# A change to a kernel

A Trainium2 kernel in raw Bass. Each change is traced through the code before it is run; then its result is given, and at the end why.

## The inputs

From the reference program:

~~~python
D_MODEL = 1024
BATCH = 1
SEQ = 256
DEPTH = 1
A_HEAD_DIM = 64
A_HEADS = D_MODEL // A_HEAD_DIM
A_GROUP_SIZE = 4
A_KV_HEADS = A_HEADS // A_GROUP_SIZE
A_WIDTH = A_HEADS * A_HEAD_DIM
A_KV_WIDTH = A_KV_HEADS * A_HEAD_DIM
CMP_BLOCK = 32
CMP_STRIDE = 16
SEL_BLOCK = 64
N_SELECT = 16
WINDOW = 512
Q_BLOCK = 128
FORCE_SCORE = 1.0e4
POOL_WINDOWS = (2, 4, 8, 16)
B_WIDTH = D_MODEL
POOL_GROUP = B_WIDTH // len(POOL_WINDOWS)
HG_EXPAND = 128
C_WIDTH = D_MODEL
HG_HEADS = C_WIDTH // HG_EXPAND
HG_VDIM = C_WIDTH // HG_HEADS
HG_CHUNK = 64
N_BRANCH = 3
BRANCH_WIDTH = D_MODEL
NORM_EPS = 1e-6
SPLIT_SIZES = (
    A_WIDTH,
    A_KV_WIDTH, A_KV_WIDTH,
    A_KV_WIDTH, A_KV_WIDTH,
    A_KV_WIDTH, A_KV_WIDTH,
    3 * A_HEADS,
    A_WIDTH,
    B_WIDTH, B_WIDTH,
    C_WIDTH, C_WIDTH, C_WIDTH, C_WIDTH,
    N_BRANCH * D_MODEL,
)
SPLIT_POINTS = tuple(int(v) for v in np.cumsum(SPLIT_SIZES)[:-1])
N_IN = int(sum(SPLIT_SIZES))
_drawn_inputs = setup_inputs
def setup_inputs(seed: int = 0) -> dict:
    key = jax.random.key(seed)
    ks = jax.random.split(key, 14)
    def nrm(k, shape, s):
        return jax.random.normal(k, shape, jnp.float32) * s
    return {
        'x': nrm(ks[0], (BATCH, SEQ, D_MODEL), 1.0),
        'pre_norm': 1.0 + nrm(ks[1], (DEPTH, D_MODEL), 0.05),
        'w_in': nrm(ks[2], (DEPTH, D_MODEL, N_IN), D_MODEL ** -0.5),
        'cmp_pe_k': nrm(ks[3], (DEPTH, CMP_BLOCK, A_HEAD_DIM), 0.1),
        'cmp_pe_v': nrm(ks[4], (DEPTH, CMP_BLOCK, A_HEAD_DIM), 0.1),
        'cmp_w_k': nrm(ks[5], (DEPTH, CMP_BLOCK, A_HEAD_DIM, A_HEAD_DIM), (CMP_BLOCK * A_HEAD_DIM) ** -0.5),
        'cmp_w_v': nrm(ks[6], (DEPTH, CMP_BLOCK, A_HEAD_DIM, A_HEAD_DIM), (CMP_BLOCK * A_HEAD_DIM) ** -0.5),
        'pool_w': nrm(ks[7], (DEPTH, len(POOL_WINDOWS), POOL_GROUP, POOL_GROUP), POOL_GROUP ** -0.5),
        'pool_scale': 1.0 + nrm(ks[8], (DEPTH, B_WIDTH), 0.1),
        'hgrn_lb_logits': nrm(ks[9], (DEPTH, C_WIDTH), 1.0),
        'hgrn_norm': 1.0 + nrm(ks[10], (DEPTH, C_WIDTH), 0.05),
        'w_branch': nrm(ks[11], (DEPTH, N_BRANCH, BRANCH_WIDTH, D_MODEL), BRANCH_WIDTH ** -0.5),
        'w_out': nrm(ks[12], (DEPTH, D_MODEL, D_MODEL), D_MODEL ** -0.5),
        'post_norm': 1.0 + nrm(ks[13], (DEPTH, D_MODEL), 0.05),
    }
def setup_inputs(seed=0):
    import zlib
    import numpy as np
    out = dict(_drawn_inputs(seed))
    spreads = {}
    factors = {}
    for name, (base, spread) in spreads.items():
        noise = np.random.default_rng([zlib.crc32(name.encode()), seed]).standard_normal(out[name].shape)
        drawn = base * np.exp(spread * noise) if base else spread * noise
        out[name] = __import__('jax').numpy.asarray(drawn.astype(out[name].dtype))
    for name, factor in factors.items():
        out[name] = (out[name] * factor).astype(out[name].dtype)
    return out
~~~

## The kernel

This version passes the check below. Parts that the changes do not touch are left out, as marked.

~~~python
from contextlib import ExitStack
import concourse.bass as bass
from concourse import mybir
F32 = mybir.dt.float32
F32R = mybir.dt.float32r
BF16 = mybir.dt.bfloat16
ALU = mybir.AluOpType
ACT = mybir.ActivationFunctionType
AX_X = mybir.AxisListType.X
P = 128
D = 1024
T = 256
KC = D // P
TT = T // P
SLAB = 256
HEADS, HEAD, GROUPS = 16, 64, 4
HPG = HEADS // GROUPS
CB, CS = 32, 16
NCMP = (T - CB) // CS + 1
SCALE = HEAD ** -0.5
HG = 8
EPS = 1e-6
WINDOWS = (2, 4, 8, 16)
LEVELS = (128, 64, 32, 16, 8, 4, 2, 1)
C_Q, C_KC, C_VC, C_KS, C_VS, C_KW, C_VW = 0, 1024, 1280, 1536, 1792, 2048, 2304
C_GATE, C_ASILU, C_BV, C_BSILU = 2560, 2608, 3632, 4656
C_HQ, C_HF, C_HI, C_CSILU, C_MERGE = 5680, 6704, 7728, 8752, 9776
GATES = 3 * HEADS
K_MASK, K_ID, K_ONE = 0, 448, 576
K_CMASK, K_VALID, K_COUNT = 704, 734, 736
K_ROWS, K_ALL = 800, 804
K_CAUSAL = K_ALL
K_SEL = K_CAUSAL + P
K_COLS = K_SEL + GROUPS * P
V_PRE, V_LB, V_HN, V_PS, V_PEK, V_PEV = 0, 8, 16, 24, 32, 64
V_ALL = 96
# ... lines 37 to 51 left out
SLABS = plan_slabs()
NS = len(SLABS)
FIRST_A, FIRST_B = 4, 5
LAST = NS - 5
WHERE = {(s[0], s[1]) + tuple(s[4:]): i for i, s in enumerate(SLABS)}
TOKEN_MAJOR = ("hv", "vs", "vw", "out")
BY_ACT = ("f", "gate", "bv", "q", "ks", "kw", "silu", "merge", "out")
BY_DVE = ("hq", "hv", "kc", "vc", "ks", "kw", "vs", "vw", "q", "silu", "branch", "out")
ACT_READS = [sum(x[0] in BY_ACT for x in SLABS[:i + 1]) for i in range(NS)]
DVE_READS = [sum(x[0] in BY_DVE for x in SLABS[:i + 1]) for i in range(NS)]
U0 = 9
CK, CV, CX, SC, TURN = 27, 28, 29, 31, 34
H0 = 32
G0 = 36
NU = HG * TT
def trunk(nc, x, small, consts, w_in, cmp_w, pool_w, w_branch, w_out, post_norm, out):
    ctx = ExitStack()
    with ctx:
        def sb(name, shape, dt=F32):
            return ctx.enter_context(nc.sbuf_tensor(name, shape, dt))
        def sem(name):
            return ctx.enter_context(nc.semaphore(name))
        ps = ctx.enter_context(nc.psum_tensor("ps", [P, 8, 512], F32))
        ps_flat = ps[:].rearrange("p a b -> p (a b)")
        W = sb("W", [P, 3, KC, SLAB])
        WH = sb("WH", [P, 3, KC, SLAB], F32R)
        WL = sb("WL", [P, 2, KC, SLAB], F32R)
# ... lines 79 to 82 left out
        with nc.sbuf_tensor("QS1", [P, 8, T], F32R) as QS1, nc.sbuf_tensor("skip", [P, 4, 2048], F32), \
                nc.sbuf_tensor("QS0", [P, 8, T], F32R) as QS0, nc.sbuf_tensor("KS", [P, 2, GROUPS, 2, T], F32R) as KS:
            pass
        R = sb("R", [P, 8, 2048])
        OC = sb("OC", [P, HG, T])
        PM = sb("PM", [P, 2, 640])
        PT1 = sb("PT1", [P, 768])
        CP = sb("CP", [P, 2048])
        BR = sb("BR", [P, 2, 512])
        VV = sb("VV", [P, 2, TT, SLAB])
        CVD = sb("CVD", [P, 4, GROUPS * HEAD])
        CKS = sb("CKS", [P, 2, GROUPS, 16], F32R)
        TG = sb("TG", [P, 2, 512])
        K = sb("K", [P, K_ALL])
        V = sb("V", [P, V_ALL])
        IB = sb("IB", [P, P], BF16)
        MB = sb("MB", [P, P], BF16)
        GL = sb("GL", [P, T])
        GT = sb("GT", [P, TT, GATES])
        st = sb("st", [P, 176])
        HK = R[:, 0, :].rearrange("p (h t) -> p h t", h=HG)
        HA = R[:, 1, :].rearrange("p (h t) -> p h t", h=HG)
        HQ = R[:, 2, :].rearrange("p (h t) -> p h t", h=HG)
        HV = R[:, 3, :].rearrange("p (i n) -> p i n", i=TT)
        QK = [R[:, 4 + 2 * b:6 + 2 * b, :].rearrange("p a (l h t) -> p (a l) h t", h=2, t=T) for b in range(2)]
# ... lines 108 to 110 left out
        QS = [QS0, QS1]
        BV = HA
        PP = R[:, 2, 0:1536].rearrange("p (a n) -> p a n", a=2)
        M = R[:, 3, :].rearrange("p (c t) -> p c t", c=KC)
        WC = R[:, 4, :].rearrange("p (a j e) -> p a j e", a=2, e=HEAD)
        SEL = R[:, 3, 0:GROUPS * P]
        OA = R[:, 4, :].rearrange("p (c t) -> p c t", c=KC)
        PW = OC[:].rearrange("p h t -> p (h t)").rearrange("p (g k n) -> p g k n", g=4, k=2)
        MX = BV
        WA = R[:, 3, 1024:1536].rearrange("p (c t) -> p c t", c=2)
        WB = R[:, 3, 1536:2048].rearrange("p (c t) -> p c t", c=2)
        XR = R[:, 0, :].rearrange("p (i n) -> p i n", i=TT)
        POST = R[:, 1, 0:D]
        Y = R[:, 4, :].rearrange("p (i n) -> p i n", i=TT)
        OUT = R[:, 6, :].rearrange("p (i n) -> p i n", i=TT)
        SQ = TG[:, 0, 0:T]
        LR = TG[:, 0, T:2 * T]
        RS = TG[:, 1, 0:T]
        PTS = [PM[:].rearrange("p a b -> p (a b)")[:, 0:768], PT1[:]]
        U = PM[:].rearrange("p a b -> p (a b)")[:, 768:1280]
        cpe = CP[:, 0:1920].rearrange("p (v j g c) -> p v j g c", v=2, g=GROUPS, c=NCMP)
        CSB = R[0:GROUPS * NCMP, 2, 1536:1536 + HEAD]
        SM = CP[:, 1024:1504].rearrange("p (i h c) -> p i h c", i=TT, h=HEADS)
        PC = CP[:, 0:1024].rearrange("p (i h c) -> p i h c", i=TT, h=HEADS)
        PCT = CP[:, 1024:2048].rearrange("p (g t) -> p g t", g=GROUPS)
        ident = K[:, K_ID:K_ID + P]
        ones = K[:, K_ONE:K_ONE + P]
        st_x, st_r = st[:, 0:2], st[:, 2:4]
        st_lb = st[:, 8:48].rearrange("p (a h) -> p a h", a=5)
        st_hn, st_ps = st[:, 48:56], st[:, 56:64]
        st_eps = st[:, 64:65]
# ... lines 142 to 144 left out
        st_mx, st_cs = st[:, 90:122], st[:, 122:154]
# ... lines 146 to 157 left out
        s_hp, s_hpv, s_hss = sem("hg_scores"), sem("hg_values"), sem("hg_squares")
        s_cpe = sem("cmp_pe")
# ... lines 160 to 163 left out
        s_ln, s_hexp, s_hsq, s_hrs = sem("hg_ln"), sem("hg_exp"), sem("hg_sq"), sem("hg_rstd")
        s_cexp, s_exp, s_apt, s_aoa = sem("cmp_exp"), sem("at_exp"), sem("at_pt_act"), sem("at_out")
# ... lines 166 to 170 left out
        s_hoc, s_hn = sem("hg_out"), sem("hg_normed")
        s_ckh, s_ck, s_cv, s_csm, s_cpc, s_pct = sem("ck_hi"), sem("ck_lo"), sem("cv_out"), sem("cmp_sm"), sem("cmp_probs"), sem("pct_dve")
        s_cvd, s_nb, s_aw, s_apv2 = sem("cvd_out"), sem("at_max"), sem("at_weight"), sem("at_pt_dve")
        s_br = sem("branch_out")
        s_px, s_gg = sem("pool_out"), sem("gates_done")
# ... lines 176 to 178 left out
        def slab_source(s):
            kind, n, w, col = SLABS[s][:4]
            src = {"in": w_in[0], "out": w_out[0]}.get(w)
            if src is None:
                src = w_branch[0, w]
            width = GATES if kind == "gate" else SLAB
            return src[:, col:col + width].rearrange("(k p) n -> p k n", p=P), width
        def width(s):
            return GATES if SLABS[s][0] == "gate" else SLAB
        def bank(s):
            return ps[:, s % 2, :]
        def head(h):
            return h // 2, h % 2, h // HPG
        def queries(h, i):
            return QS[h // 8][:, h % 8, P * i:P * i + P]
        def last_rows(i):
            return ps[:, (NS - 1) % 2 if i == 0 else 2, 0:SLAB]
        ck_out = ps[0:64, 5, 0:GROUPS * NCMP].rearrange("p (g c) -> p g c", g=GROUPS)
        def query_halves(s):
            n = SLABS[s][1]
            q = QS[n // 2][:].rearrange("p (m e) t -> p m e t", e=2)[:, 2 * (n % 2):2 * (n % 2) + 2]
            b = bank(s).rearrange("p (m t) -> p m t", m=2)
            return [(b[64 * e:64 * e + 64], q[64 * e:64 * e + 64, :, e], q[64 - 64 * e:128 - 64 * e, :, e])
                    for e in range(2)]
        def key_halves(s, part):
            a = 0 if SLABS[s][0] == "ks" else 1
            k = KS[:, part, :, a].rearrange("p (m e) t -> p m e t", e=2)
            b = bank(s).rearrange("p (m t) -> p m t", m=2)
            return [(b[64 * e:64 * e + 64], k[64 * e:64 * e + 64, :, e], k[64 - 64 * e:128 - 64 * e, :, e])
                    for e in range(2)]
# ... lines 209 to 211 left out
            def load_slab(s):
                if s >= 3:
                    sp.wait_ge(s_lo, s - 2)
                if s == 3:
                    sp.wait_ge(s_lo0p, 1)
                src, n = slab_source(s)
                sp.dma_start(W[:, s % 3, :, 0:n], src).then_inc(s_land[s % 3], 16)
# ... lines 219 to 255 left out
        def _(pool):
            chain = [0]
            def link(ins):
                chain[0] += 1
                ins.then_inc(s_pc, 1)
                pool.wait_ge(s_pc, chain[0])
# ... lines 262 to 282 left out
            def pool_group(g):
# ... lines 284 to 298 left out
                link(pool.tensor_tensor(dst[:, :, 0:w], cur[:, :, 0:w], cnt.to_broadcast((P, 2, w)), ALU.mult))
                pool.tensor_tensor(src, dst, src, ALU.subtract).then_inc(s_pool, 1)
            def scale_head(h):
                pool.wait_ge(s_aw, h + 1)
                w = st_w[:, h % 2]
                pp = PP[:, h % 2]
                for j in range(2):
                    pool.tensor_scalar(pp[:, 256 * j:256 * j + 256], pp[:, 256 * j:256 * j + 256],
                                       w[:, j:j + 1], None, ALU.mult)
                for j in range(2):
                    last = pool.tensor_scalar(pp[:, 512 + 128 * j:640 + 128 * j], pp[:, 512 + 128 * j:640 + 128 * j],
                                              w[:, 2 + j:3 + j], None, ALU.mult)
                last.then_inc(s_scl, 1)
            def add_merged(b, n):
                k = 4 * (2 - b) + n
                pool.wait_ge(s_read_v, DVE_READS[WHERE[("branch", n, b)]])
                m = M[:, 2 * n:2 * n + 2, :].rearrange("p c t -> p (c t)")
                if b < 2:
                    pool.wait_ge(s_madd, k - 3)
                    pool.tensor_tensor(m, m, U, ALU.add).then_inc(s_madd, 1)
                else:
                    pool.tensor_copy(m, U).then_inc(s_madd, 1)
# ... lines 321 to 328 left out
        def _(act):
            chain = [0]
            def link(ins):
                chain[0] += 1
                ins.then_inc(s_ac, 1)
                act.wait_ge(s_ac, chain[0])
            def hi(s):
                act.wait_ge(s_land[s % 3], 16 * (s // 3 + 1))
                if s >= 3:
                    act.wait_ge(s_prod, s - 2)
                n = width(s)
                act.activation(WH[:, s % 3, :, 0:n], W[:, s % 3, :, 0:n], ACT.Copy).then_inc(s_hi, 1)
            def mix(s):
                if s == U0 - 5:
                    for p in range(4):
                        act.wait_ge(s_fk, p + 1)
                        f = OC[:, 2 * p:2 * p + 2, :]
                        act.activation(f, f, ACT.Ln).then_inc(s_ln, 1)
                for p in range(4):
                    if s == U0 - 3 + 4 * p:
# ... lines 349 to 352 left out
                        act.activation(q[:, 0, :, 0:P], q[:, 0, :, 0:P], ACT.Exp)
                        act.activation(q[:, 1:8].rearrange("p l h t -> p (l h t)"),
                                       q[:, 1:8].rearrange("p l h t -> p (l h t)"), ACT.Exp).then_inc(s_hexp, 1)
                for h in range(HG):
                    if s == U0 + 2 + 2 * h:
                        act.wait_ge(s_hoc, h + 1)
                        act.activation(SQ, OC[:, h, :], ACT.Square).then_inc(s_hsq, 1)
                    if s == U0 + 3 + 2 * h:
                        act.wait_ge(s_hss, h + 1)
                        if h:
                            act.wait_ge(s_hn, h)
                        link(act.activation(LR, ps[:, 7, 0:T], ACT.Ln, scale=1.0 / P, bias=st_eps))
                        act.activation(RS, LR, ACT.Exp, scale=-0.5).then_inc(s_hrs, 1)
                if s == CK:
                    act.wait_ge(s_cpe, 1)
                    for half in range(2):
                        last = act.activation(CKS[64 * half:64 * half + 64, 0, :, 0:NCMP], ck_out, ACT.Copy)
                    last.then_inc(s_ckh, 1)
                if s == TURN:
                    act.wait_ge(s_cpe, 5)
                    act.activation(PCT[:, 0:2].rearrange("p g t -> p (g t)"), ps[:, 6, :],
                                   ACT.Copy).then_inc(s_pct_a, 1)
                h = s - H0 - 2
                if 0 <= h < HEADS:
                    act.wait_ge(s_at, h + 1)
                    if h >= 2:
                        act.wait_ge(s_apv, h // 2)
                    act.activation(PTS[h % 2][:, 0:512], ps[:, 4, :], ACT.Copy).then_inc(s_apt, 1)
                h = s - H0 - 3
                if 0 <= h < HEADS and h % 2:
                    act.wait_ge(s_apv, h // 2 + 1)
                    act.activation(OA[:, h // 2, :], ps[:, 6, 0:T], ACT.Copy, scale=0.5).then_inc(s_aoa, 1)
                h = s - H0
                if 0 <= h < HEADS:
# ... lines 387 to 398 left out
                if s == SC + 1:
                    act.wait_ge(s_csm, 1)
                    sm = SM.rearrange("p i h c -> p (i h c)")
                    act.activation(sm, sm, ACT.Exp).then_inc(s_cexp, 1)
                if s >= 1 and SLABS[s - 1][0] == "silu":
                    n, b = SLABS[s - 1][1], SLABS[s - 1][4]
# ... lines 405 to 408 left out
                    act.activation(bH[:, 2 * n:2 * n + 2, :].rearrange("p c t -> p (c t)"), BR[:, k % 2, :],
                                   ACT.Copy).then_inc(s_bhi, 1)
                if s == LAST:
                    for n in range(3):
                        merged_hi(n)
            def merged_hi(n):
                act.wait_ge(s_mfin, n + 1)
                act.wait_ge(s_prod, WHERE[("merge", 3, 0)] + 1)
                act.activation(hH[:, 2 * n:2 * n + 2, :].rearrange("p c t -> p (c t)"),
                               M[:, 2 * n:2 * n + 2, :].rearrange("p c t -> p (c t)"),
                               ACT.Copy, scale=0.5).then_inc(s_mhi, 1)
            def read(s):
                kind, n = SLABS[s][:2]
# ... lines 422 to 427 left out
                elif kind == "gate":
                    act.activation(GL[0:GATES, :], bank(s)[0:GATES, 0:T], ACT.Tanh, scale=0.5).then_inc(s_read_a, 1)
                elif kind == "bv":
                    act.wait_ge(s_sub, 4)
                    act.activation(BV[:, 2 * n:2 * n + 2, :].rearrange("p c t -> p (c t)"), bank(s),
                                   ACT.Copy).then_inc(s_read_a, 1)
                elif kind == "q":
                    if n < 2:
# ... lines 436 to 447 left out
                elif kind in ("silu", "merge"):
                    if s == WHERE[("silu", 0, 2)]:
                        act.wait_ge(s_hn, HG)
                    if s >= WHERE[("silu", 2, 2)]:
                        act.wait_ge(s_read_v, DVE_READS[s - 1] - (0 if SLABS[s - 1][0] == "branch" else 1))
                    act.activation(TG[:, tslot(s), :], bank(s), ACT.Tanh, scale=0.5).then_inc(s_read_a, 1)
                else:
                    if n:
# ... lines 456 to 461 left out
                    last.then_inc(s_read_a, 1)
            act.dma_start(K[:, K_ID:K_CMASK], consts[:, K_ID:K_CMASK]).then_inc(s_small, 16)
            act.dma_start(V[:], small).then_inc(s_small, 16)
            act.wait_ge(s_init, 1)
            act.activation(st_q[:, 0:1], st_eps, ACT.Sqrt)
            for i in range(TT):
                act.wait_ge(s_x[i], 16)
                link(act.activation(sq[:, i, :], xin[:, i, :], ACT.Square, accum_out=st_x[:, i:i + 1]))
                act.activation(st_t[:, i:i + 1], st_x[:, i:i + 1], ACT.Sqrt, scale=1.0 / D,
                               bias=st_eps).then_inc(s_hx, 1)
            act.wait_ge(s_first, 16)
            act.activation(WH[:, 0, 0:FIRST_A, :], W[:, 0, 0:FIRST_A, :], ACT.Copy).then_inc(s_hi0a, 1)
            act.wait_ge(s_small, 32)
            for c in range(KC):
                act.wait_ge(s_xt, c // 2 + 1)
                act.activation(hH[:, c, :], ps[:, 2 + c // 2, 256 * (c % 2):256 * (c % 2) + 256], ACT.Copy,
                               scale=V[:, V_PRE + c:V_PRE + c + 1]).then_inc(s_hx, 1)
            hi(1)
            act.wait_ge(s_lbd, 1)
            act.activation(st_lb[:, 1], st_lb[:, 0], ACT.Exp).then_inc(s_lbe, 1)
            hi(2)
            for s in range(NS - 1):
# ... lines 484 to 490 left out
            for i in range(TT):
                act.wait_ge(s_last, i + 1)
                act.activation(PP[:, i, 0:256], last_rows(i), ACT.Square, accum_out=st_o[:, i, 3:4]).then_inc(s_osq, 1)
                act.wait_ge(s_fin_ss, i + 1)
                act.activation(st_q[:, i:i + 1], st_t[:, i:i + 1], ACT.Sqrt, scale=1.0 / D,
                               bias=st_eps).then_inc(s_root, 1)
        @block.vector
        def _(dve):
            chain = [0]
            def link(ins):
                chain[0] += 1
                ins.then_inc(s_dc, 1)
                dve.wait_ge(s_dc, chain[0])
            def lo(s):
                dve.wait_ge(s_hi, s)
                if s >= 2:
                    dve.wait_ge(s_prod, s - 1)
                n = width(s)
                dve.tensor_tensor(WL[:, s % 2, :, 0:n], W[:, s % 3, :, 0:n], WH[:, s % 3, :, 0:n],
                                  ALU.subtract).then_inc(s_lo, 1)
            def forget(p):
                dve.wait_ge(s_read_a, ACT_READS[WHERE[("f", p)]])
                for h in range(2 * p, 2 * p + 2):
                    last = dve.tensor_scalar(OC[:, h, :], OC[:, h, :], st_lb[:, 4, h:h + 1], st_lb[:, 3, h:h + 1],
                                             ALU.mult, ALU.add)
                link(last)
                link(dve.tensor_scalar(HK[:, 2 * p:2 * p + 2, :], OC[:, 2 * p:2 * p + 2, :], -1.0, 1.0,
                                       ALU.mult, ALU.add))
                dve.tensor_scalar(OC[:, 2 * p:2 * p + 2, :], OC[:, 2 * p:2 * p + 2, :], 1e-18, None,
                                  ALU.max).then_inc(s_fk, 1)
            def mix(s):
                if 1 <= s <= 4:
# ... lines 523 to 529 left out
                                                          OC[:, h, i * P:(i + 1) * P], 0.0, ALU.mult, ALU.add)
                    last.then_inc(s_scan, 1)
                for h in range(HG):
                    if s == U0 + 2 + 2 * h:
                        dve.wait_ge(s_hpv, 2 * h + 2)
                        dve.tensor_copy(OC[:, h, :], ps[:, 6, 0:T]).then_inc(s_hoc, 1)
                    if s == U0 + 3 + 2 * h:
                        dve.wait_ge(s_hrs, h + 1)
                        dve.scalar_tensor_tensor(out=OC[:, h, :], in0=OC[:, h, :], scalar=st_hn[:, h:h + 1], in1=RS,
                                                 op0=ALU.mult, op1=ALU.mult).then_inc(s_hn, 1)
                for h in range(HG):
                    if s == U0 - 2 + 2 * h:
                        dve.wait_ge(s_hexp, h // 2 + 1)
                        for i, b in enumerate(LEVELS):
                            ev = QK[h // 2 % 2][:, i, h % 2].rearrange("p (n w) -> p n w", w=2 * b)
# ... lines 545 to 550 left out
                if s == CK:
                    dve.wait_ge(s_ckh, 1)
                    for half in range(2):
                        last = dve.tensor_tensor(CKS[64 * half:64 * half + 64, 1, :, 0:NCMP], ck_out,
                                                 CKS[0:64, 0, :, 0:NCMP], ALU.subtract)
                    last.then_inc(s_ck, 1)
                if s == CV:
                    dve.wait_ge(s_cpe, 2)
                    dve.tensor_copy(CSB, ps[0:GROUPS * NCMP, 6, 0:HEAD]).then_inc(s_cv, 1)
                if s == CX:
                    link(dve.memset(PC.rearrange("p i h c -> p (i h c)"), 0.0))
                    dve.wait_ge(s_gt, 1)
                    dve.tensor_scalar(GT[:], ps[:, 4, 0:TT * GATES].rearrange("p (i n) -> p i n", i=TT), 1.0, 0.5,
                                      ALU.add, ALU.mult).then_inc(s_gg, 1)
                    dve.wait_ge(s_cpe, 3)
                    for i in range(4):
                        last = dve.tensor_scalar(CVD[:, i, :], ps[:, 6, 0:256], K[:, K_ROWS + i:K_ROWS + i + 1], None,
                                                 ALU.mult)
                    last.then_inc(s_cvd, 1)
                if s == SC + 1:
                    dve.wait_ge(s_cpe, 4)
                    for i in range(TT):
                        sc = ps[:, 7 - i, :].rearrange("p (h b c) -> p b h c", b=2, c=16)
                        cm = K[:, K_CMASK + 15 * i:K_CMASK + 15 * i + 15].rearrange("p (a c) -> p a c", a=1)
                        last = dve.scalar_tensor_tensor(out=SM[:, i], in0=sc[:, 0, :, 0:NCMP], scalar=SCALE,
                                                        in1=cm.to_broadcast((P, HEADS, NCMP)),
                                                        op0=ALU.mult, op1=ALU.add)
                    link(last)
                    for i in range(TT):
                        sc = ps[:, 7 - i, :].rearrange("p (h b c) -> p b h c", b=2, c=16)
                        last = dve.scalar_tensor_tensor(out=SM[:, i], in0=sc[:, 1, :, 0:NCMP], scalar=SCALE,
                                                        in1=SM[:, i], op0=ALU.mult, op1=ALU.add)
                    link(last)
                    smf = SM.rearrange("p i h c -> p (i h) c")
                    link(dve.tensor_reduce(st_mx, smf, AX_X, ALU.max))
                    mxv = st_mx.rearrange("p (h c) -> p h c", c=1)
                    dve.tensor_tensor(smf, smf, mxv.to_broadcast((P, 32, NCMP)), ALU.subtract).then_inc(s_csm, 1)
                if s == SC + 2:
                    dve.wait_ge(s_cexp, 1)
                    dve.wait_ge(s_gg, 1)
                    smf = SM.rearrange("p i h c -> p (i h) c")
                    link(dve.tensor_reduce(st_cs, smf, AX_X, ALU.add))
                    link(dve.tensor_scalar(st_cs, st_cs, 1e-30, None, ALU.max))
                    link(dve.reciprocal(st_cs, st_cs))
                    for i in range(TT):
                        gv = GT[:, i, :].rearrange("p (h j) -> p h j", j=3)[:, :, 0]
                        last = dve.scalar_tensor_tensor(out=st_mx[:, 16 * i:16 * i + 16],
                                                        in0=st_cs[:, 16 * i:16 * i + 16],
                                                        scalar=K[:, K_VALID + i:K_VALID + i + 1], in1=gv,
                                                        op0=ALU.mult, op1=ALU.mult)
                    link(last)
                    mxv = st_mx.rearrange("p (h c) -> p h c", c=1)
                    dve.tensor_tensor(PC.rearrange("p i h c -> p (i h) c")[:, :, 0:NCMP], smf,
                                      mxv.to_broadcast((P, 32, NCMP)), ALU.mult).then_inc(s_cpc, 1)
                if s == TURN:
                    dve.wait_ge(s_cpe, 5)
                    dve.tensor_copy(PCT[:, 2:4].rearrange("p g t -> p (g t)"), ps[:, 7, :]).then_inc(s_pct, 1)
                g = s - G0
                if 0 <= g < 4:
                    dve.wait_ge(s_pmix, g + 1)
# ... lines 611 to 614 left out
                if s >= 1 and SLABS[s - 1][0] == "silu":
# ... lines 616 to 618 left out
                    dve.tensor_tensor(bL[:, 2 * n:2 * n + 2, :].rearrange("p c t -> p (c t)"), BR[:, k % 2, :],
                                      bH[:, 2 * n:2 * n + 2, :].rearrange("p c t -> p (c t)"),
                                      ALU.subtract).then_inc(s_blo, 1)
                if s == LAST:
                    for n in range(3):
                        merged_lo(n)
            def merged_lo(n):
                dve.wait_ge(s_mhi, n + 1)
                dve.scalar_tensor_tensor(out=hL[:, 2 * n:2 * n + 2, :].rearrange("p c t -> p (c t)"),
                                         in0=M[:, 2 * n:2 * n + 2, :].rearrange("p c t -> p (c t)"), scalar=0.5,
                                         in1=hH[:, 2 * n:2 * n + 2, :].rearrange("p c t -> p (c t)"),
                                         op0=ALU.mult, op1=ALU.subtract).then_inc(s_mlo, 1)
            def early(s):
                u = s - U0
# ... lines 633 to 656 left out
                if 0 <= h < HEADS:
                    dve.wait_ge(s_as, h + 1)
                    dve.tensor_reduce(st_t4[:, 0:2], ps[:, 2, :].rearrange("p (a k) -> p a k", a=2), AX_X, ALU.max)
                    link(dve.tensor_reduce(st_t4[:, 2:4], ps[:, 3, 0:256].rearrange("p (a k) -> p a k", a=2),
                                           AX_X, ALU.max))
                    dve.tensor_scalar(st_nb[:, h % 2], st_t4, -SCALE, None, ALU.mult).then_inc(s_nb, 1)
            def late(s):
                h = s - H0
                if 0 <= h < HEADS:
                    dve.wait_ge(s_exp, h + 1)
                    if h >= 2:
                        dve.wait_ge(s_scl, h - 1)
                    w = st_w[:, h % 2]
                    link(dve.tensor_scalar(w, st_sum[:, h % 2], 1e-30, None, ALU.max))
                    link(dve.reciprocal(w, w))
                    dve.tensor_tensor(w[:, 0:2], w[:, 0:2], GT[:, 1, 3 * h + 1:3 * h + 3], ALU.mult)
                    dve.tensor_tensor(w[:, 2:4], w[:, 2:4], GT[:, 0, 3 * h + 1:3 * h + 3], ALU.mult)\
                        .then_inc(s_aw, 1)
            def read(s):
# ... lines 676 to 708 left out
                elif kind == "silu":
# ... lines 710 to 717 left out
                    if br == 0:
                        dve.wait_ge(s_aoa, HG)
                    if br == 1:
                        dve.wait_ge(s_px, 4)
# ... lines 722 to 725 left out
                elif kind == "branch":
# ... lines 727 to 734 left out
                    if br == 0:
                        dve.wait_ge(s_read_v, DVE_READS[s])
                        m = M[:, 2 * n:2 * n + 2, :].rearrange("p c t -> p (c t)")
                        dve.tensor_tensor(m, m, U, ALU.add).then_inc(s_mfin, 1)
                    return
                elif kind == "out":
# ... lines 741 to 744 left out
                last.then_inc(s_read_v, 1)
            dve.memset(st_eps, EPS).then_inc(s_init, 1)
            dve.memset(CKS[:, :, :, NCMP:16].bitcast(F32), 0.0)
            for i, n in ((0, D), (1, D // 2), (1, D)):
# ... lines 749 to 751 left out
                part = xin[:, i, (D // 2 if i and n == D else 0):n]
                dve.tensor_scalar(part, part, st_r[:, i:i + 1], None, ALU.mult).then_inc(s_xn, 1)
            dve.wait_ge(s_hi0a, 1)
            dve.tensor_tensor(WL[:, 0, 0:FIRST_A, :], W[:, 0, 0:FIRST_A, :], WH[:, 0, 0:FIRST_A, :],
# ... lines 756 to 804 left out
        def _(pe):
            def compressed_scores(i, h):
                o = ps[:, 7 - i, 32 * h:32 * h + 32].rearrange("p (b c) -> p b c", b=2)
                return pe.matmul(o, queries(h, i), CKS[:, :, h // HPG, :], start=(h == 0), stop=(h == HEADS - 1))
            def product(s):
# ... lines 810 to 829 left out
                for c, k in order:
# ... lines 831 to 845 left out
                    for j, (l, r) in enumerate(pairs):
                        mm = pe.matmul(o, l, r, start=(k == 0 and j == 0 and not (split and c)),
                                       stop=(k == KC - 1 and j == 2 and not (split and not c)))
                        if small:
                            i, h = small.pop(0)
                            last = compressed_scores(i, h)
                            if not small:
                                last.then_inc(s_cpe, 1)
                    if s == NS - 1 and k == KC - 1:
                        mm.then_inc(s_last, 1)
                if s < NS - 1:
                    mm.then_inc(s_prod, 1)
            def hg_scores(u):
                h, i = u // 2, u % 2
                p, hp = h // 2, h % 2
                if i == 0:
                    pe.wait_ge(s_hmul, h + 1)
                if u >= 2:
                    pe.wait_ge(s_hmask, u - 1)
                b0 = 2 + 2 * (u % 2)
                q = QK[p % 2]
                for lv in range(1, 8):
                    b = LEVELS[lv]
                    t = q[:, lv, hp, P * i:P * i + P]
                    up = t.rearrange("p (n w) -> p n w", w=2 * b)[:, :, b:2 * b]
                    if lv == 1:
                        pe.matmul(ps[0:b, b0, 0:64], t[:, 0:b], up, start=True, stop=True)
                    else:
                        pe.matmul(ps[:, b0, 64 * (lv - 1):64 * lv], t, up, start=(lv == 2), stop=(lv == 7))
                mm = pe.matmul(ps[:, b0 + 1, 0:P], ones, HQ[:, h, P * i:P * i + P], start=True, stop=(i == 0))
                if i:
                    mm = pe.matmul(ps[:, b0 + 1, P:2 * P], q[:, 0, hp, 0:P], q[:, 0, hp, P:T], start=False, stop=True)
                mm.then_inc(s_hp, 1)
            def hg_values(u):
                h, i = u // 2, u % 2
                pe.wait_ge(s_hmask, u + 1)
                pe.wait_ge(s_read_v, DVE_READS[WHERE[("hv", h // 2)]])
                if h and i == 0:
                    pe.wait_ge(s_hoc, h)
                o = ps[:, 6, P * i:P * i + P]
                v = HV[:, i, P * h:P * h + P]
                pm = PM[:, u % 2]
                mm = pe.matmul(o, v, pm[:, 0:P], start=True, stop=(i == 0))
                if i:
                    mm = pe.matmul(o, HV[:, 0, P * h:P * h + P], pm[:, P:2 * P], start=False, stop=True)
                mm.then_inc(s_hpv, 1)
            def compress(a):
                pe.wait_ge(s_cw, 32)
                pe.wait_ge(s_read_v, DVE_READS[WHERE[("vc", 0)]])
                if a:
                    pe.wait_ge(s_hoc, HG)
                for j in range(CB // 2):
                    rows = cpe[:, a, j].rearrange("p g c -> p (g c)")
# ... lines 899 to 901 left out
                    else:
                        mm = pe.matmul(ps[0:HEAD, 5, 0:GROUPS * NCMP], WC[:, a, j, :], rows,
                                       start=(j == 0), stop=(j == CB // 2 - 1))
                mm.then_inc(s_cpe, 1)
            def mix(s):
                if 0 <= s - U0 < NU:
                    hg_scores(s - U0)
                if 0 <= s - U0 - 1 < NU:
                    hg_values(s - U0 - 1)
                for h in range(HG):
                    if s == U0 + 3 + 2 * h:
                        pe.wait_ge(s_hsq, h + 1)
                        if h:
                            pe.wait_ge(s_hrs, h)
                        pe.matmul(ps[:, 7, 0:T], ones, SQ, start=True, stop=True).then_inc(s_hss, 1)
                if s == CK:
                    pe.wait_ge(s_read_a, ACT_READS[WHERE[("gate", 0)]])
                    for i in range(TT):
                        mm = pe.transpose(ps[:, 4, GATES * i:GATES * i + GATES], GL[0:GATES, P * i:P * i + P],
                                          ident[0:GATES, 0:GATES])
                    mm.then_inc(s_gt, 1)
# ... lines 923 to 925 left out
                if s == CX:
                    pe.wait_ge(s_cv, 1)
                    pe.wait_ge(s_sel, 16)
                    for g in range(GROUPS):
                        mm = pe.matmul(ps[:, 6, HEAD * g:HEAD * g + HEAD], SEL[0:GROUPS * NCMP, P * g:P * g + P],
                                       CSB, start=(g == 0), stop=(g == GROUPS - 1))
                    mm.then_inc(s_cpe, 1)
                if s == TURN:
                    pe.wait_ge(s_cpc, 1)
                    pe.wait_ge(s_cvd, 1)
                    for g in range(GROUPS):
                        for i in range(TT):
                            mm = pe.transpose(ps[:, 6 + g // 2, 256 * (g % 2) + P * i:256 * (g % 2) + P * i + P],
                                              PC[:, i, 4 * g:4 * g + 4, :].rearrange("p h c -> p (h c)"), ident)
                    mm.then_inc(s_cpe, 1)
                if 0 <= s - H0 - 3 < HEADS and (s - H0 - 3) % 2:
                    at_values((s - H0 - 3) // 2)
# ... lines 943 to 959 left out
            def at_scores(h):
# ... lines 961 to 974 left out
                pe.matmul(ps[:, 3, 0:256].rearrange("p (a k) -> p a k", a=2), IB[:], mask,
                          start=False, stop=True).then_inc(s_as, 1)
            def at_turn(h):
                pe.wait_ge(s_scl, h + 1)
                if h:
                    pe.wait_ge(s_apt, h)
                    pe.wait_ge(s_apv2, h)
                pp = PP[:, h % 2]
                o = ps_flat[:, 512 * 4:512 * 4 + 768]
                for a in range(2):
                    pe.transpose(o[:, 384 * a:384 * a + 128], pp[:, 512 + 128 * a:640 + 128 * a], ident)
                    pe.transpose(o[:, 384 * a + 128:384 * a + 256], pp[:, 256 * a:256 * a + 128], ident)
                    mm = pe.transpose(o[:, 384 * a + 256:384 * a + 384], pp[:, 256 * a + 128:256 * a + 256], ident)
                mm.then_inc(s_at, 1)
# ... lines 989 to 996 left out
                def steps(h):
                    g = h // HPG
                    d = slice(HEAD * g, HEAD * g + HEAD)
                    pt = PTS[h % 2]
                    out = [(0, CVD[:, h % HPG, d], PCT[:, g, :])]
                    for a in range(2):
                        out += [(0, VV[:, a, 0, d], pt[:, 384 * a:384 * a + 256]),
                                (P, VV[:, a, 1, d], pt[:, 384 * a + 256:384 * a + 384])]
                    return out
# ... lines 1006 to 1039 left out
def mixing(s):
    return U0 <= s < U0 + NU or H0 <= s < H0 + HEADS
def tslot(s):
    return s % 2
# ... lines 1044 to 1067 left out
def kernel(x, pre_norm, w_in, cmp_pe_k, cmp_pe_v, cmp_w_k, cmp_w_v, pool_w, pool_scale,
# ... lines 1069 to 1072 left out
    def by_partition(v):
        return np.asarray(v).reshape(KC, P).T
    def twice(pe):
        t = np.asarray(pe)[0].T
        return np.concatenate([t, t], axis=0)
# ... lines 1078 to 1088 left out
    args = [nc.dram_tensor(n, a.shape, mybir.dt.from_np(a.dtype), kind="ExternalInput").ap()
            for n, a in arrays.items()]
    out = nc.dram_tensor("out", (1, T, D), F32, kind="ExternalOutput").ap()
# ... lines 1092 to 1095 left out
~~~

## The check

Each version is built for the chip and then run in the instruction-level simulator with its race detector on. The run must end, and the outputs must be finite and agree with the reference within bounds. A version can fail by a data race, a semaphore race, a deadlock, NaN or inf, wrong values, a read of memory that it has not written, or a refusal by the build. The simulator fills memory that was never written with NaN and refuses most reads of bytes that still belong to an earlier tile. The race detector takes semaphore waits and drains, with what follows from them, as order. Queue order serves between TensorE's matmuls and transposes, except in the row-tile case below; on another engine it does not order a compute instruction's write after an earlier compute instruction's read, whatever the distance. It also counts as data races, when nothing orders them, two engines on one PSUM bank and 32-partition quadrant, reads included; two matmuls from different row tiles of one tiling mode into one bank and quadrant; and two Pool instructions in which different Q7 cores both read or both write the same 16 partitions, the cores being counted from each operand's start partition. A wait on an engine's compute instruction covers its earlier compute instructions. Most reads of SBUF or PSUM bytes last written under another tensor's name are refused, padding included.

## Change 1, to the kernel above

~~~diff
--- before.py
+++ after.py
@@ -123,9 +123,8 @@
         POST = R[:, 1, 0:D]
         Y = R[:, 4, :].rearrange("p (i n) -> p i n", i=TT)
         OUT = R[:, 6, :].rearrange("p (i n) -> p i n", i=TT)
-        SQ = TG[:, 0, 0:T]
-        LR = TG[:, 0, T:2 * T]
-        RS = TG[:, 1, 0:T]
+        SQ = TG[:, 0, :].rearrange("p (e t) -> p e t", e=2)
+        RS = TG[:, 1, :].rearrange("p (e t) -> p e t", e=2)
         PTS = [PM[:].rearrange("p a b -> p (a b)")[:, 0:768], PT1[:]]
         U = PM[:].rearrange("p a b -> p (a b)")[:, 768:1280]
         cpe = CP[:, 0:1920].rearrange("p (v j g c) -> p v j g c", v=2, g=GROUPS, c=NCMP)
@@ -356,18 +355,15 @@
                 for h in range(HG):
                     if s == U0 + 2 + 2 * h:
                         act.wait_ge(s_hoc, h + 1)
-                        act.activation(SQ, OC[:, h, :], ACT.Square).then_inc(s_hsq, 1)
-                    if s == U0 + 3 + 2 * h:
-                        act.wait_ge(s_hss, h + 1)
-                        if h:
-                            act.wait_ge(s_hn, h)
-                        link(act.activation(LR, ps[:, 7, 0:T], ACT.Ln, scale=1.0 / P, bias=st_eps))
-                        act.activation(RS, LR, ACT.Exp, scale=-0.5).then_inc(s_hrs, 1)
-                if s == CK:
-                    act.wait_ge(s_cpe, 1)
-                    for half in range(2):
-                        last = act.activation(CKS[64 * half:64 * half + 64, 0, :, 0:NCMP], ck_out, ACT.Copy)
-                    last.then_inc(s_ckh, 1)
+                        act.activation(SQ[:, h % 2], OC[:, h, :], ACT.Square).then_inc(s_hsq, 1)
+                for p in range(HG // 2):
+                    if s == U0 + 5 + 4 * p:
+                        act.wait_ge(s_hss, p + 1)
+                        if p:
+                            act.wait_ge(s_hn, 2 * p)
+                        rs = RS.rearrange("p e t -> p (e t)")
+                        link(act.activation(rs, ps[:, 7, :], ACT.Ln, scale=1.0 / P, bias=st_eps))
+                        act.activation(rs, rs, ACT.Exp, scale=-0.5).then_inc(s_hrs, 1)
                 if s == TURN:
                     act.wait_ge(s_cpe, 5)
                     act.activation(PCT[:, 0:2].rearrange("p g t -> p (g t)"), ps[:, 6, :],
@@ -533,9 +529,9 @@
                     if s == U0 + 2 + 2 * h:
                         dve.wait_ge(s_hpv, 2 * h + 2)
                         dve.tensor_copy(OC[:, h, :], ps[:, 6, 0:T]).then_inc(s_hoc, 1)
-                    if s == U0 + 3 + 2 * h:
-                        dve.wait_ge(s_hrs, h + 1)
-                        dve.scalar_tensor_tensor(out=OC[:, h, :], in0=OC[:, h, :], scalar=st_hn[:, h:h + 1], in1=RS,
+                    if s == U0 + 5 + 4 * (h // 2):
+                        dve.wait_ge(s_hrs, h // 2 + 1)
+                        dve.scalar_tensor_tensor(out=OC[:, h, :], in0=OC[:, h, :], scalar=st_hn[:, h:h + 1], in1=RS[:, h % 2],
                                                  op0=ALU.mult, op1=ALU.mult).then_inc(s_hn, 1)
                 for h in range(HG):
                     if s == U0 - 2 + 2 * h:
@@ -567,41 +563,6 @@
                         last = dve.tensor_scalar(CVD[:, i, :], ps[:, 6, 0:256], K[:, K_ROWS + i:K_ROWS + i + 1], None,
                                                  ALU.mult)
                     last.then_inc(s_cvd, 1)
-                if s == SC + 1:
-                    dve.wait_ge(s_cpe, 4)
-                    for i in range(TT):
-                        sc = ps[:, 7 - i, :].rearrange("p (h b c) -> p b h c", b=2, c=16)
-                        cm = K[:, K_CMASK + 15 * i:K_CMASK + 15 * i + 15].rearrange("p (a c) -> p a c", a=1)
-                        last = dve.scalar_tensor_tensor(out=SM[:, i], in0=sc[:, 0, :, 0:NCMP], scalar=SCALE,
-                                                        in1=cm.to_broadcast((P, HEADS, NCMP)),
-                                                        op0=ALU.mult, op1=ALU.add)
-                    link(last)
-                    for i in range(TT):
-                        sc = ps[:, 7 - i, :].rearrange("p (h b c) -> p b h c", b=2, c=16)
-                        last = dve.scalar_tensor_tensor(out=SM[:, i], in0=sc[:, 1, :, 0:NCMP], scalar=SCALE,
-                                                        in1=SM[:, i], op0=ALU.mult, op1=ALU.add)
-                    link(last)
-                    smf = SM.rearrange("p i h c -> p (i h) c")
-                    link(dve.tensor_reduce(st_mx, smf, AX_X, ALU.max))
-                    mxv = st_mx.rearrange("p (h c) -> p h c", c=1)
-                    dve.tensor_tensor(smf, smf, mxv.to_broadcast((P, 32, NCMP)), ALU.subtract).then_inc(s_csm, 1)
-                if s == SC + 2:
-                    dve.wait_ge(s_cexp, 1)
-                    dve.wait_ge(s_gg, 1)
-                    smf = SM.rearrange("p i h c -> p (i h) c")
-                    link(dve.tensor_reduce(st_cs, smf, AX_X, ALU.add))
-                    link(dve.tensor_scalar(st_cs, st_cs, 1e-30, None, ALU.max))
-                    link(dve.reciprocal(st_cs, st_cs))
-                    for i in range(TT):
-                        gv = GT[:, i, :].rearrange("p (h j) -> p h j", j=3)[:, :, 0]
-                        last = dve.scalar_tensor_tensor(out=st_mx[:, 16 * i:16 * i + 16],
-                                                        in0=st_cs[:, 16 * i:16 * i + 16],
-                                                        scalar=K[:, K_VALID + i:K_VALID + i + 1], in1=gv,
-                                                        op0=ALU.mult, op1=ALU.mult)
-                    link(last)
-                    mxv = st_mx.rearrange("p (h c) -> p h c", c=1)
-                    dve.tensor_tensor(PC.rearrange("p i h c -> p (i h) c")[:, :, 0:NCMP], smf,
-                                      mxv.to_broadcast((P, 32, NCMP)), ALU.mult).then_inc(s_cpc, 1)
                 if s == TURN:
                     dve.wait_ge(s_cpe, 5)
                     dve.tensor_copy(PCT[:, 2:4].rearrange("p g t -> p (g t)"), ps[:, 7, :]).then_inc(s_pct, 1)
@@ -660,6 +621,41 @@
                     link(dve.tensor_reduce(st_t4[:, 2:4], ps[:, 3, 0:256].rearrange("p (a k) -> p a k", a=2),
                                            AX_X, ALU.max))
                     dve.tensor_scalar(st_nb[:, h % 2], st_t4, -SCALE, None, ALU.mult).then_inc(s_nb, 1)
+                if s == SC + 1:
+                    dve.wait_ge(s_cpe, 4)
+                    for i in range(TT):
+                        sc = ps[:, 7 - i, :].rearrange("p (h b c) -> p b h c", b=2, c=16)
+                        cm = K[:, K_CMASK + 15 * i:K_CMASK + 15 * i + 15].rearrange("p (a c) -> p a c", a=1)
+                        last = dve.scalar_tensor_tensor(out=SM[:, i], in0=sc[:, 0, :, 0:NCMP], scalar=SCALE,
+                                                        in1=cm.to_broadcast((P, HEADS, NCMP)),
+                                                        op0=ALU.mult, op1=ALU.add)
+                    link(last)
+                    for i in range(TT):
+                        sc = ps[:, 7 - i, :].rearrange("p (h b c) -> p b h c", b=2, c=16)
+                        last = dve.scalar_tensor_tensor(out=SM[:, i], in0=sc[:, 1, :, 0:NCMP], scalar=SCALE,
+                                                        in1=SM[:, i], op0=ALU.mult, op1=ALU.add)
+                    link(last)
+                    smf = SM.rearrange("p i h c -> p (i h) c")
+                    link(dve.tensor_reduce(st_mx, smf, AX_X, ALU.max))
+                    mxv = st_mx.rearrange("p (h c) -> p h c", c=1)
+                    dve.tensor_tensor(smf, smf, mxv.to_broadcast((P, 32, NCMP)), ALU.subtract).then_inc(s_csm, 1)
+                if s == SC + 2:
+                    dve.wait_ge(s_cexp, 1)
+                    dve.wait_ge(s_gg, 1)
+                    smf = SM.rearrange("p i h c -> p (i h) c")
+                    link(dve.tensor_reduce(st_cs, smf, AX_X, ALU.add))
+                    link(dve.tensor_scalar(st_cs, st_cs, 1e-30, None, ALU.max))
+                    link(dve.reciprocal(st_cs, st_cs))
+                    for i in range(TT):
+                        gv = GT[:, i, :].rearrange("p (h j) -> p h j", j=3)[:, :, 0]
+                        last = dve.scalar_tensor_tensor(out=st_mx[:, 16 * i:16 * i + 16],
+                                                        in0=st_cs[:, 16 * i:16 * i + 16],
+                                                        scalar=K[:, K_VALID + i:K_VALID + i + 1], in1=gv,
+                                                        op0=ALU.mult, op1=ALU.mult)
+                    link(last)
+                    mxv = st_mx.rearrange("p (h c) -> p h c", c=1)
+                    dve.tensor_tensor(PC.rearrange("p i h c -> p (i h) c")[:, :, 0:NCMP], smf,
+                                      mxv.to_broadcast((P, 32, NCMP)), ALU.mult).then_inc(s_cpc, 1)
             def late(s):
                 h = s - H0
                 if 0 <= h < HEADS:
@@ -908,12 +904,13 @@
                     hg_scores(s - U0)
                 if 0 <= s - U0 - 1 < NU:
                     hg_values(s - U0 - 1)
-                for h in range(HG):
-                    if s == U0 + 3 + 2 * h:
-                        pe.wait_ge(s_hsq, h + 1)
-                        if h:
-                            pe.wait_ge(s_hrs, h)
-                        pe.matmul(ps[:, 7, 0:T], ones, SQ, start=True, stop=True).then_inc(s_hss, 1)
+                for p in range(HG // 2):
+                    if s == U0 + 5 + 4 * p:
+                        pe.wait_ge(s_hsq, 2 * p + 2)
+                        if p:
+                            pe.wait_ge(s_hrs, p)
+                        pe.matmul(ps[:, 7, :], ones, SQ.rearrange("p e t -> p (e t)"), start=True,
+                                  stop=True).then_inc(s_hss, 1)
                 if s == CK:
                     pe.wait_ge(s_read_a, ACT_READS[WHERE[("gate", 0)]])
                     for i in range(TT):
~~~

### Trace

1. The hunks in order.
   - Views: `SQ` and `RS` become two 256-column halves of `TG[:, 0]` and `TG[:, 1]`; `LR` goes.
   - ACT `mix`: Square writes `SQ[:, h % 2]`; Ln and Exp run per pair at `U0 + 5 + 4 * p` on bank 7, 512 columns, with `s_hss`, `s_hn`, `s_hrs`. The block `if s == CK:` (`s_cpe`, `CKS[..., 0, ...]`, `s_ckh`) is deleted.
   - DVE `mix`: normalising of heads moves to `U0 + 5 + 4 * (h // 2)`, reading `RS[:, h % 2]`.
   - DVE `mix` to `early`: the `SC + 1` and `SC + 2` softmax blocks move, touching banks 6 and 7, `SM`, `PC`, `st_mx`, `st_cs`, `s_csm`, `s_cpc`.
   - PE `mix`: the sum of squares becomes one 512-column matmul per pair into bank 7.

2. Views and widths. `TG` is `[P, 2, 512]`, so `SQ` and `RS` are `[P, 2, 256]`. The matmul output `ps[:, 7, :]` is 512 fp32, exactly one bank, and the moving operand is 512 columns of fp32 SBUF. Both lie within the limits that the Trainium skill gives for one matmul. `LR` has no remaining printed user: Ln writes `rs` and Exp reads it in place after `link`, which waits on `s_ac`. Shapes close here.

3. Is the `SQ` half overwritten while PE still reads it? With U0 = 9, Square for h = 0 falls at s = 11 and for h = 1 at s = 13. PE reads both at s = 14 behind `pe.wait_ge(s_hsq, 2 * p + 2)`, value 2. Square for h = 2 falls at s = 15. ACT has by then passed `act.wait_ge(s_hss, p + 1)` at s = 14, value 1, which PE raises on that matmul. A middle pair, p = 1: squares at 15 and 17, matmul at 18 with `s_hsq` at 4, next overwrite at 19 after `s_hss` 2. The last, p = 3: squares at 23 and 25, matmul at 26 with `s_hsq` at 8. Ordered throughout.

4. Is bank 7 or `RS` reused too soon? PE for p = 1 waits `s_hrs` at 1. That increment is on the Exp, behind the linked Ln that read bank 7, so the read is finished. ACT for p = 1 waits `s_hn` at 2 before rewriting `RS`; DVE makes two increments at s = 14, one for h = 0 and one for h = 1, each on the instruction reading `RS`. For p = 3 the wait is 6, after six heads. The total of `s_hn` remains 8, so `act.wait_ge(s_hn, HG)` before the first printed silu use of `TG` still has its count.

5. Does the pairing form a cycle? At s = 14 PE needs `s_hsq` 2, from ACT at s = 13, which needs `s_hoc` 2, from DVE at s = 13, which needs `s_hpv` 4. `hg_values(3)` raises that at PE s = 13. DVE at s = 14 waits `s_hrs` 1, from ACT at s = 14, which needs PE at s = 14. `hg_values` is called before the sum of squares in the same `mix`. The chain runs forward; no cycle is seen in the printed lines. The OC write by the normalise follows the copy and the Square of the same head through `s_hsq`, `s_hss`, `s_hrs`.

6. Do the moved softmax blocks lose a producer? SC + 1 = 32 = H0. In `early` they come after the `s_nb` block for the same s, so `s_nb` for head 0 precedes `s_csm`. ACT's exponential at s = 32 waits `s_csm` 1, and DVE at s = 33 waits `s_cexp` 1. `GT` is guarded by `s_gg` 1, and the memset of `PC` is linked at s = 31. PE at TURN = 34 waits `s_cpc` 1. The call order of `early`, `mix` and `late` is left out, so its effect on other waits is not decided here; no printed contradiction appears.

7. Which waits went with the deleted ACT block, and which remain for its increment? The removed lines were
   `act.wait_ge(s_cpe, 1)`, two Copies from `ck_out` into `CKS[64 * half:64 * half + 64, 0, :, 0:NCMP]`, and `last.then_inc(s_ckh, 1)`.
   DVE `mix` is untouched at this place: `if s == CK: dve.wait_ge(s_ckh, 1)`, followed by subtraction of `CKS[0:64, 0, :, 0:NCMP]` and `last.then_inc(s_ck, 1)`.
   The added lines of the diff contain `s_hsq`, `s_hrs`, `s_hn`, `s_csm`, `s_cpc` and `s_hss`, but nowhere `s_ckh`. Searching the printed kernel, `s_ckh` occurs in the `sem("ck_hi")` declaration, in the deleted increment and in that DVE wait. No printed producer remains.

8. Might a left-out line raise `s_ckh`? Those lines are unchanged by the diff. An extra increment there in the passing version would have let the wait for 1 be met by something other than the Copies which produce the subtraction's operand, unless it followed them. Nothing printed suggests such a line.

9. What happens at s = 27, then? DVE finishes its s = 26 work (p = 3: `s_hrs` 4, `s_hn` 7 and 8), reaches `mix(27)`, and blocks on `s_ckh` at 0. It is an in-order queue, so everything after it is held: `s_ck` never rises, the `CV` copy and `s_cv` never come, and `s_gg`, `s_cvd` at s = 31 never come. PE blocks at the latest at `if s == CX: pe.wait_ge(s_cv, 1)`. ACT blocks at the latest at s = 32 on `s_csm`. No engine can raise `s_ckh`, so the run cannot end.

10. Does the missing write appear earlier as an unwritten read? The DVE subtraction reading the unwritten `CKS` high part stands behind the blocked wait. `compressed_scores`, reading both parts of `CKS`, emits its `s_cpe` increment later than CX, and PE is already held at `s_cv`. The `memset` of `CKS[:, :, :, NCMP:16]` covers padding only. So no read of the missing bytes is needed to stop the kernel; the stuck wait comes first.

11. Weighing. The pairing of squares and rstd closes on counts, and the moved softmax closes as far as printed. The orphaned `dve.wait_ge(s_ckh, 1)` is met on no schedule, because its only printed increment was deleted with the ACT `CK` block. A data race in step 3 or 4 was not found. The forecast is a hang at slab 27 on the Vector engine.

Verdict before the run: it deadlocks (chance of passing: 3 in 100).

### Result

The version deadlocked.

~~~text
DeadlockException: Deadlock detected!
simulate(): machine quiescent with 21 timeline(s) still parked — deadlock:
  core 0 I-126: parked on SemWait { wait: SyncWait { sync_type: semaphore, id: 149, ant_name: Some("w_lo"), wait_mode: sem_ge_imm, wait_value: Some(30), wait_reg: None }, receive_overhead_ns: 0 }
  core 0 I-1798: parked on SemWait { wait: SyncWait { sync_type: semaphore, id: 163, ant_name: Some("ck_hi"), wait_mode: sem_ge_imm, wait_value: Some(1), wait_reg: None }, receive_overhead_ns: 7 }
  core 0 I-353: parked on SemWait { wait: SyncWait { sync_type: semaphore, id: 171, ant_name: Some("at_weight"), wait_mode: sem_ge_imm, wait_value: Some(1), wait_reg: None }, receive_overhead_ns: 35 }
[cut]
~~~

## Trying a fix

Step 7 found this fault. The message, which is cut, shows I-1798 parked on `ck_hi` at wait value 1, the name declared for `s_ckh`. A repair can supply the two high-part Copies and their increment on ACT at `s == CK`, behind `s_cpe` 1.

~~~diff
--- before.py
+++ after.py
@@ -365,4 +365,9 @@
                         link(act.activation(rs, ps[:, 7, :], ACT.Ln, scale=1.0 / P, bias=st_eps))
                         act.activation(rs, rs, ACT.Exp, scale=-0.5).then_inc(s_hrs, 1)
+                if s == CK:
+                    act.wait_ge(s_cpe, 1)
+                    for half in range(2):
+                        last = act.activation(CKS[64 * half:64 * half + 64, 0, :, 0:NCMP], ck_out, ACT.Copy)
+                    last.then_inc(s_ckh, 1)
                 if s == TURN:
                     act.wait_ge(s_cpe, 5)
~~~

The Copies supply both the increment that Vector awaits and the high part it subtracts. They stand after the last pair's rstd at s = 26, their place in the passing kernel, so no new ordering arises. The risk is a second fault hidden until now: the softmax blocks moved into `early`, whose call order is left out, or the upper half of `RS`. The printed counts close for both, so a pass is likely. Chance of passing: 88 in 100.

The patched version passed the check.

The pass confirms the cause: restoring the two Copies and their increment on `s_ckh` lets the run end with right values. This cures the fault, since DVE again subtracts a written high part, and it adds no order beyond what the kernel had. Nothing of the pairing or of the softmax move is given up. Both passed together with the restored block, so neither is proven alone, and the patched version was not run on a chip.

## Why change 1 failed

The deciding rule comes from the code and the message: a `wait_ge` passes only once increments have brought the semaphore to its value. Before the change, ACT's two Copies from `ck_out`, behind `act.wait_ge(s_cpe, 1)`, both wrote the high part and released the DVE subtraction.

A chip would hang too (not run): the Trainium skill, in "Debugging Trainium Hangs", lists unsatisfiable semaphore waits as a cause of kernel hangs.

The trace in hindsight. The forecast before the first run was right. Step 7 decided it by listing every printed use of `s_ckh`; step 9 followed the stall.

Step 6 says "the memset of `PC` is linked at s = 31", and step 9 says "`s_gg`, `s_cvd` at s = 31 never come". All of these stand under `if s == CX:`, and `CK, CV, CX, SC, TURN = 27, 28, 29, 31, 34` makes that 29; 31 is `SC`. Neither slip affects the outcome.

The deadlock settles step 8's doubt: no left-out line raised `s_ckh` before the engines stopped. Step 6 left the order of `early`, `mix` and `late` open; the patched version passes with the softmax in `early`, so the simulator accepts it.

To carry over. When a diff removes lines, search for every semaphore that they incremented and check that each surviving wait can still reach its count.
